# A change to a kernel

A Trainium2 kernel in raw Bass for eight cores. Each change is traced through the code before it is run; then its result is given, and at the end why.

## The inputs

From the reference program:

~~~python
D_MODEL = 1024
BATCH = 16
SEQ = 2048
DEPTH = 1
RET_HEADS = 4
RET_DK = 256
RET_DV = 512
RET_QK_W = RET_HEADS * RET_DK
RET_V_W = RET_HEADS * RET_DV
RET_CHUNK = 128
ROPE_BASE = 10000.0
POOL_WINDOWS = (2, 4, 8, 16)
POOL_GROUPS = 4
POOL_GROUP_W = 256
POOL_W = POOL_GROUPS * POOL_GROUP_W
IN_SIZES = (RET_QK_W, RET_QK_W, RET_V_W, RET_V_W, POOL_W, D_MODEL, D_MODEL)
IN_W = sum(IN_SIZES)
D_FF = 2816
N_MOD = 9
EPS = 1e-6
def setup_inputs(seed: int = 0) -> dict:
    key = jax.random.key(seed)
    ks = jax.random.split(key, 20)
    f = jnp.float32
    def nrm(k, shape, s):
        return jax.random.normal(k, shape, f) * s
    L, D = DEPTH, D_MODEL
    return {
        "x": nrm(ks[0], (BATCH, SEQ, D), 1.0),
        "c": nrm(ks[1], (BATCH, D), 1.0),
        "ada_w": nrm(ks[2], (L, D, N_MOD * D), 0.5 * D ** -0.5),
        "ada_b": nrm(ks[3], (L, N_MOD * D), 0.01),
        "norm_ffn1": 1.0 + nrm(ks[4], (L, D), 0.02),
        "ffn1_w13": nrm(ks[5], (L, D, 2 * D_FF), D ** -0.5),
        "ffn1_w2": nrm(ks[6], (L, D_FF, D), D_FF ** -0.5),
        "norm_mix": 1.0 + nrm(ks[7], (L, D), 0.02),
        "w_in": nrm(ks[8], (L, D, IN_W), D ** -0.5),
        "ret_gn_w": 1.0 + nrm(ks[9], (L, RET_V_W), 0.02),
        "w_ret_branch": nrm(ks[10], (L, RET_V_W, D), RET_V_W ** -0.5),
        "pool_lin": nrm(ks[11], (L, POOL_GROUPS, POOL_GROUP_W, POOL_GROUP_W), POOL_GROUP_W ** -0.5),
        "pool_scale": 1.0 + nrm(ks[12], (L, POOL_W), 0.1),
        "w_pool_branch": nrm(ks[13], (L, POOL_W, D), POOL_W ** -0.5),
        "w_out": nrm(ks[14], (L, D, D), D ** -0.5),
        "norm_ffn2": 1.0 + nrm(ks[15], (L, D), 0.02),
        "ffn2_w13": nrm(ks[16], (L, D, 2 * D_FF), D ** -0.5),
        "ffn2_w2": nrm(ks[17], (L, D_FF, D), D_FF ** -0.5),
        "norm_final": 1.0 + nrm(ks[18], (D,), 0.02),
    }
~~~

## The kernel

This version passes the check below. Parts that the changes do not touch are left out, as marked.

~~~python
import numpy as np
from contextlib import ExitStack
import concourse.bass as bass
import concourse.mybir as mybir
from concourse.bass_utils import run_bass_kernel_spmd
F32 = mybir.dt.float32
BF16 = mybir.dt.bfloat16
U8 = mybir.dt.uint8
AF = mybir.ActivationFunctionType
ALU = mybir.AluOpType
NCORES = 8
D = 1024
SEQ = 2048
BPC = 2
T = 512
NT = SEQ // T
NTILES = BPC * NT
# ... lines 18 to 24 left out
def _consts():
    half = 128
    inv = (1.0 / (10000.0 ** (np.arange(half, dtype=np.float32) / half))).astype(np.float32)
# ... lines 28 to 31 left out
    cs = np.stack([cosT.reshape(128, NT, T), sinT.reshape(128, NT, T)], axis=0).transpose(2, 1, 0, 3)
# ... lines 33 to 46 left out
    cst = np.concatenate([ident, mask.reshape(128, 512), kdec, epst, rcfix.reshape(128, 64)], axis=1).astype(np.float32)
    cdec = [float(np.exp(lg[h] * 128.0)) for h in range(4)]
    return np.ascontiguousarray(cs), cst, cdec
C_ID, C_MASK, C_KDEC, C_EPS, C_RC, C_END = 0, 128, 640, 644, 648, 712
V_GN, V_PS, V_FIN = 104, 120, 96
class Fill:
    def __init__(self, seq, bank, use):
        self.seq, self.bank, self.use = seq, bank, use
        self.full = seq + 1
        self.free = use + 1
class Banks:
# ... lines 58 to 62 left out
    def take(self, *key, bank=None):
# ... lines 64 to 66 left out
        elif bank == "high":
# ... lines 68 to 76 left out
def build_program():
    cs_np, cst_np, cdec = _consts()
    nc = bass.Bass("TRN2", target_bir_lowering=False)
    def din(name, shape, dt=F32):
        return nc.dram_tensor(name, list(shape), dt, kind="ExternalInput").ap()
# ... lines 82 to 85 left out
    w13_d = [din("ffn1_w13", [11, 4, 128, 1024]), din("ffn2_w13", [11, 4, 128, 1024])]
    w2_d = [din("ffn1_w2", [8, 4, 128, 704]), din("ffn2_w2", [8, 4, 128, 704])]
    win_d = din("w_in", [18, 4, 128, 1024])
    wr_d = din("w_ret", [8, 128, 16, 128])
    pl_d = din("pool_lin_t", [128, 4, 2, 256])
    wp_d = din("w_pool", [4, 128, 2, 1024])
    wo_d = din("w_out", [2, 4, 128, 1024])
    cs_d = din("cossin", [NT, 128, 2, T])
    cst_d = din("cst", [128, C_END])
    out_d = nc.dram_tensor("out", [NTILES, 128, 8, T], F32, kind="ExternalOutput").ap()
    def scr(name, shape):
        return nc.dram_tensor(name, list(shape), BF16, kind="Internal").ap()
    s13 = [scr("s13_0", [11, 128, 4096]), scr("s13_1", [11, 128, 4096])]
    s2 = [scr("s2_0", [8, 128, 2816]), scr("s2_1", [8, 128, 2816])]
    sin_s = scr("s_in", [18, 128, 4096])
    sr = scr("s_r", [8, 128, 16, 128])
    sp_s = scr("s_p", [2, 128, 4096])
    so_s = scr("s_o", [2, 128, 4096])
    xs_d = nc.dram_tensor("x_between", [NTILES, 128, 8, T], F32, kind="Internal").ap()
# ... lines 105 to 108 left out
    def sb(off, shape, dt):
# ... lines 110 to 114 left out
        elif len(shape) == 3:
            ap = ap.rearrange("p (a b c) -> p a b c", a=shape[0], b=shape[1])
        return ap
    def psf(f, c0=0, c1=512):
        return pst[f.bank][:, c0:c1]
    def psh(f, c0=0, c1=1024):
        return pst[f.bank][:, :].bitcast(BF16)[:, c0:c1]
    stF = sb(32768, (4, 2, 512), F32)
    stB = sb(49152, (4, 2, 512), BF16)
    hT = [sb(57344, (8, 512), BF16), sb(65536, (8, 512), BF16)]
    cosv = sb(73728, (512,), F32)
    sinv = sb(75776, (512,), F32)
    cossin = sb(73728, (2, 512), F32)
    cst = sb(77824, (C_END,), F32)
# ... lines 129 to 133 left out
    Asc = sb(M0 + 1664, (3, 2, 8), F32)
# ... lines 135 to 150 left out
    xT = [sb(0, (8, 512), F32), sb(16384, (8, 512), F32), sb(32768, (8, 512), F32), ar(16384, (8, 512), F32)]
# ... lines 152 to 163 left out
    plT = sb(73728, (4, 2, 256), BF16)
# ... lines 165 to 171 left out
    rsd = ar(57344, (512,), F32)
# ... lines 173 to 175 left out
    v_tok = ar(16384, (4, 2048), BF16)
    sgT = ar(32768, (16, 512), BF16)
    rtmp = [[ar(32768 + 8192 * j + 2048 * i, (512,), F32) for i in range(4)] for j in range(2)]
    kd = ar(49152, (4, 256), BF16)
    S_sb = [ar(51200, (512,), BF16), ar(52224, (512,), BF16)]
# ... lines 181 to 189 left out
    def sem(name):
        return es.enter_context(nc.semaphore(name))
    full = sem("psum_full")
    free = [sem(f"bank_free{i}") for i in range(8)]
# ... lines 194 to 196 left out
    s_mods = sem("mod_scales")
    s_ada = [sem(f"ada_buffer{i}") for i in range(6)]
    s_ad = sem("ada_product")
# ... lines 200 to 203 left out
    s_plT = sem("pool_lin_loaded")
# ... lines 205 to 209 left out
    for name, n in (("w13_0", 11), ("w2_0", 8), ("in", 18), ("o", 2), ("w13_1", 11), ("w2_1", 8)):
# ... lines 211 to 213 left out
    s_xs = [[sem(f"x{j}_half{i}_stored") for i in range(2)] for j in range(4)]
    s_cs = sem("cos_sin_loaded")
    s_out = sem("out_stored")
    s_sq = sem("squares")
    s_sum = sem("squares_added")
    s_rsd = sem("rms_reciprocal")
    s_xn = sem("x_normed")
    s_h = sem("h_written")
# ... lines 222 to 228 stand in the diff
    s_vq = sem("head_var_eps")
    s_sq4 = sem("head_std")
    s_rcp = sem("head_reciprocal")
    s_rs4 = sem("head_scale")
# ... lines 233 to 242 left out
    ps = Banks()
    stages = ([("J", p) for p in range(NTILES // 2)] + [("M", t) for t in range(NTILES)]
              + [("F", t) for t in range(NTILES)])
    def early_norm(kind, t):
        return (t - 1, 3) if kind == "F" and t else None
    def late_norms(kind, t):
        if kind == "J":
            return [(2 * t + 2, 0), (2 * t + 3, 0)] if t < 3 else [(0, 1)]
        if kind == "M":
# ... lines 252 to 262 left out
    def normed_at(j, dc):
        return xT[2 + j[0]][:, dc, :] if job[j] < 2 else tmpn[dc % 2]
    def up_order(p):
        first = [(0, 0), (1, 0), (0, 1), (1, 1)] if p == 0 else []
        return first + [(blk, j) for blk in range(len(first) // 2, 11) for j in range(2)]
# ... lines 268 to 283 left out
    for kind, t in stages:
        if kind in "JF":
            l = 0 if kind == "J" else 1
            for blk in range(11):
                loads.append(((t, f"w13_{l}", blk), rows(s13[l][blk], 8), (8, 512)))
            for ds in range(8):
                loads.append(((t, f"w2_{l}", ds), rows(s2[l][ds], NS), (NS, 128)))
        else:
            for blk in range(18):
                loads.append(((t, "in", blk), rows(sin_s[blk], 8), (8, 512)))
            for blk in range(4):
                loads.append(((t, "r", blk), sr[2 * blk:2 * blk + 2].rearrange("h p e c -> p h e c"), (2, 16, 128)))
            for blk in range(2):
                loads.append(((t, "p", blk), rows(sp_s[blk], 8), (8, 512)))
            for blk in range(2):
# ... lines 299 to 315 stand in the diff
    ada_before = [max([i for i in range(j) if ada_buffer[i] == ada_buffer[j]], default=None) for j in range(72)]
    ada_loads = {}
    for j in range(16, 72):
        ada_loads.setdefault(ada_block[ada_before[j]] + 5 if ada_before[j] >= 16 else 0, []).append(j)
    ada_use = [ada_buffer[:j].count(ada_buffer[j]) for j in range(72)]
    @block.tensor
    def _(e):
        def begin(*key, bank=None):
            f = ps.take(*key, bank=bank)
            if f.use:
                e.wait_ge(free[f.bank], f.use)
# ... lines 327 to 333 left out
        def evacuated(*key):
            f = ps[key]
            e.wait_ge(free[f.bank], f.free)
        def norm_sum(j):
            f = begin("norm", *j)
            if j in by_pe:
                for dc in range(8):
                    e.wait_ge(s_sq, 8 * job[j] + dc + 1)
                    i = e.matmul(psf(f), lhsT=onesb, rhs=sq[:, dc, :], start=dc == 0, stop=dc == 7)
            else:
                e.wait_ge(s_sum, 7 * nth_sum[j] + 7)
                i = e.matmul(psf(f), lhsT=onesb, rhs=sqsumb, start=True, stop=True)
            i.then_inc(full, 1)
        def up(t, l, blk, w, sl):
            s = 2 * blk + sl
            for half in range(2):
                f = begin("up", t, l, s, half)
                for dc in range(8):
                    if s == 0 and half == 0:
                        e.wait_ge(s_h, 8 * nth_norm[t, 2 * l] + dc + 1)
                    c0 = half * 256 + sl * 128
                    i = e.matmul(psf(f), lhsT=w[:, dc, c0:c0 + 128], rhs=hT[t % 2][:, dc, :], start=dc == 0, stop=dc == 7)
                i.then_inc(full, 1)
            return f
        def down(t, l, ds, w, hidden):
            f = begin("down", t, l, ds)
            for s in range(NS):
                if ds == 0:
                    evacuated("up", t, l, s, 1)
                i = e.matmul(psf(f), lhsT=w[:, s, :], rhs=hidden(s), start=s == 0, stop=s == NS - 1)
            i.then_inc(full, 1)
            return f
        def fold_pool(g):
            e.wait_ge(s_wps, 2 * g + 2)
            if g == 0:
                e.wait_ge(s_plT, 16)
            for cc in range(2):
                for n in range(2):
                    f = begin("fold", g, cc, n)
                    for jj in range(2):
                        i = e.matmul(psf(f), lhsT=plT[:, g, jj, cc * 128:(cc + 1) * 128],
                                     rhs=wpb[:, jj, n * 512:(n + 1) * 512], start=jj == 0, stop=jj == 1)
                    i.then_inc(full, 1)
        def ffn_pair(p):
            late = late_norms("J", p)
            for n, (blk, j) in enumerate(up_order(p)):
                w = weights(p, "w13_0", blk)
# ... lines 381 to 386 left out
                done_with(p, "w13_0", blk, f)
            for ds in range(8):
                w = weights(p, "w2_0", ds)
                for j in range(2):
# ... lines 391 to 397 stand in the diff
            early, late = early_norm("F", t), late_norms("F", t)
            for blk in range(11):
                w = weights(t, "w13_1", blk)
                for sl in range(2):
# ... lines 402 to 404 left out
                done_with(t, "w13_1", blk, f)
            for ds in range(8):
                w = weights(t, "w2_1", ds)
                f = down(t, 1, ds, w, lambda s: hid[:, s, :])
                done_with(t, "w2_1", ds, f)
                if ds == 0 and late:
                    norm_sum(late[0])
        def mixer(t):
            h = hT[t % 2]
            held = {}
            def project(name, i, blk0, bank=None):
# ... lines 416 to 419 left out
                for dc in range(8):
                    if name == "q" and i == 0:
                        e.wait_ge(s_h, 8 * nth_norm[t, 1] + dc + 1)
                    m = e.matmul(psf(f), lhsT=held[name][:, dc, i % 4 * 128:(i % 4 + 1) * 128], rhs=h[:, dc, :],
                                 start=dc == 0, stop=dc == 7)
                m.then_inc(full, 1)
# ... lines 426 to 431 stand in the diff
                for fc in range(8):
                    m = e.transpose(psh(f, fc * 128, (fc + 1) * 128), kT[:, fc, c * 128:(c + 1) * 128], identb)
                m.then_inc(full, 1)
            def scores(c, bank):
                f = begin("score", t, c, bank=bank)
                cs = slice(c * 128, (c + 1) * 128)
                for hd in range(4):
                    for fi in range(2):
                        fc = 2 * hd + fi
                        m = e.matmul(psf(f, hd * 128, (hd + 1) * 128), lhsT=kT[:, fc, cs], rhs=qT[:, fc, cs],
                                     start=fi == 0, stop=fi == 1)
                m.then_inc(full, 1)
            def heads_out(c):
                k = 4 * t + c
                for hd in range(4):
                    f = begin("o", t, c, hd, bank=hd)
                    if hd == 0:
# ... lines 449 to 464 stand in the diff
                    f = begin("st", t, c, hd, dc, bank="high")
                    e.matmul(psf(f), lhsT=kd[:, hd, dc * 128:(dc + 1) * 128],
                             rhs=v_tok[:, c, hd * 512:(hd + 1) * 512], start=True, stop=True).then_inc(full, 1)
            def heads_transposed(c, u, bank):
                f = begin("ot", t, c, u, bank=bank)
                for hd in (2 * u, 2 * u + 1):
                    evacuated("o", t, c, hd)
                    for e4 in range(4):
                        k = 4 * (hd - 2 * u) + e4
                        m = e.transpose(psh(f, k * 128, (k + 1) * 128), on_t[c % 2][:, hd, e4 * 128:(e4 + 1) * 128],
# ... lines 475 to 480 left out
            for nb in range(4):
                w = weights(t, "in", 4 + nb)
                for c in range(4):
                    f = begin("v", t, 4 * nb + c)
                    for dc in range(8):
                        m = e.matmul(psf(f), lhsT=h[:, dc, c * 128:(c + 1) * 128], rhs=w[:, dc, :],
# ... lines 487 to 489 left out
                if nb == 0:
                    norm_sum(late_norms("M", t)[0])
# ... lines 492 to 521 left out
            for blk in range(4):
                w = weights(t, "r", blk)
                for dl in range(2):
# ... lines 525 to 527 left out
                    for ec in range(16):
                        m = e.matmul(psf(f), lhsT=w[:, dl, ec, :], rhs=sgT[:, ec, :], start=ec == 0, stop=ec == 15)
                    m.then_inc(full, 1)
                done_with(t, "r", blk, f)
            for blk in range(2):
                w = weights(t, "p", blk)
                for dl in range(4):
                    f = begin("yp", t, 4 * blk + dl)
                    for kc in range(8):
                        if blk == 0 and dl == 0 and kc % 2 == 0:
                            if t % NT:
                                e.wait_ge(s_pd, 4 * t + kc // 2 + 1)
                            else:
                                e.wait_ge(s_pf, 4 * (t // NT) + kc // 2 + 1)
                        m = e.matmul(psf(f), lhsT=w[:, kc, dl * 128:(dl + 1) * 128], rhs=pooledT[:, kc, :],
# ... lines 543 to 545 left out
            for blk in range(2):
                w = weights(t, "o", blk)
                for dl in range(4):
                    f = begin("wo", t, 4 * blk + dl)
                    for kc in range(8):
                        if blk == 0 and dl == 0:
                            e.wait_ge(s_mg, 8 * t + kc + 1)
                        m = e.matmul(psf(f), lhsT=w[:, kc, dl * 128:(dl + 1) * 128], rhs=merged[:, kc, :],
# ... lines 554 to 558 left out
        for kind, t in stages:
            if kind == "J":
                ffn_pair(t)
            elif kind == "M":
# ... lines 563 to 567 left out
    def _(e):
        at = 0
        def ring_load():
# ... lines 571 to 574 left out
            if t == 0:
# ... lines 576 to 578 left out
                elif name == "p":
# ... lines 580 to 584 left out
        def ada_load(j):
            if ada_use[j]:
                e.wait_ge(s_ad, 2 * ada_before[j] + 2)
            e.dma_start(out=adab[ada_buffer[j]], in_=adaw_d[j]).then_inc(s_ada[ada_buffer[j]], 16)
        def wr_load(i):
            if i:
                e.wait_ge(s_wrs, i)
            else:
                e.wait_ge(s_ad, 2 * 72)
            e.dma_start(out=wrf, in_=wr_d[i]).then_inc(s_wrl, 16)
        def wr_store(i):
            e.wait_ge(s_wrs, i + 1)
            e.dma_start(out=sr[i], in_=wrb[i % 2]).then_inc(s_wrst[i % 2], 16)
        def wp_load(g):
            if g:
                e.wait_ge(s_wps, 2 * g)
            else:
                e.wait_ge(s_wrs, 8)
            e.dma_start(out=wpf, in_=wp_d[g]).then_inc(s_wpl, 16)
        def fold_store(g):
            for cc in range(2):
                kc = 2 * g + cc
                for n in range(2):
                    f = ps["fold", g, cc, n]
                    e.wait_ge(free[f.bank], f.free)
                e.dma_start(out=sp_s[:, :, kc * 512:(kc + 1) * 512].rearrange("b p c -> p b c"),
                            in_=wfold[:, cc, :].rearrange("p (b c) -> p b c", b=2)).then_inc(s_wfst, 16)
        def x_load(j, half):
            t, n = j
            b = xbuf(j)
            if n == 2 and t >= 2:
                e.wait_ge(s_fo, 8 * nth_final[t - 2, 3] + 4 * half + 4)
            elif x_use(j) > 1:
                e.wait_ge(s_xs[b][half], 16 * (x_use(j) - 1))
            if n:
                e.wait_ge(s_xs[xbuf((t, n - 1))][half], 16 * x_use((t, n - 1)))
            src = xs_d if n else x_d
            e.dma_start(out=xT[b][:, 4 * half:4 * half + 4, :], in_=src[t][:, 4 * half:4 * half + 4, :]).then_inc(
                s_x[b][half], 16)
        def x_store(j, half):
            t, n = j
            b = xbuf(j)
            f = ps["wo", t, 4 * half + 3] if n else ps["down", t, 0, 4 * half + 3]
            e.wait_ge(free[f.bank], f.free)
            e.dma_start(out=xs_d[t][:, 4 * half:4 * half + 4, :], in_=xT[b][:, 4 * half:4 * half + 4, :]).then_inc(
                s_xs[b][half], 16)
        def beside(k, n):
            kind, t = stages[k]
            before = stages[k - 1] if k else None
            if before and before[0] == "J" and n in (0, 4):
                for j in range(2):
                    x_store((2 * before[1] + j, 0), n // 4)
            if before and before[0] == "M" and n in (3, 4):
                x_store((before[1], 1), n - 3)
            if before and before[0] == "F":
# ... lines 640 to 642 left out
                if n in (10, 12):
                    for j in late_norms(kind, t):
                        x_load(j, (n - 10) // 2)
            elif n in (5, 6):
                for j in late_norms(kind, t):
                    x_load(j, n - 5)
            if kind == "J":
# ... lines 650 to 688 stand in the diff
                    ring_load()
                beside(k, n)
        for dc in range(8):
            store(NTILES - 1, dc)
        e.wait_ge(s_out, 16 * 8 * NTILES)
    @block.scalar
    def _(e):
        def square(j, dc):
# ... lines 697 to 701 left out
            e.activation(out=sq[:, dc, :] if j in by_pe else sqf[dc % 3], in_=xT[xbuf(j)][:, dc, :], func=AF.Square, bias=0.0,
                         scale=1.0).then_inc(s_sq, 1)
# ... lines 704 to 707 left out
        def root(j):
            f = ps[("norm",) + j]
            if job[j]:
# ... lines 711 to 713 left out
                else:
                    e.wait_ge(s_xn, 8 * nth_norm[before] + 8)
            e.wait_ge(full, f.full)
            e.activation(out=rsd, in_=psf(f), func=AF.Sqrt, bias=EPS, scale=1.0).then_inc(free[f.bank], 1)
# ... lines 718 to 723 stand in the diff
            f = ps["up", t, l, s, 0]
            e.wait_ge(full, f.full)
            if last:
                g = ps[last]
                e.wait_ge(free[g.bank], g.free)
            e.activation(out=dst, in_=psf(f), func=AF.Silu, bias=0.0, scale=1.0).then_inc(free[f.bank], 1)
        def folded(g):
# ... lines 731 to 734 left out
            for cc in range(2):
                for n in range(2):
                    f = ps["fold", g, cc, n]
                    e.wait_ge(full, f.full)
                    e.copy(out=wfold[:, cc, n * 512:(n + 1) * 512], in_=psf(f)).then_inc(free[f.bank], 1)
        def ffn_pair(p):
            late = late_norms("J", p)
            done = []
            for n, (blk, j) in enumerate(up_order(p)):
                for sl in range(2):
                    step, t, s = 2 * n + sl, 2 * p + j, 2 * blk + sl
                    silu(t, 0, s, sa2[step % 2], done[step - 2] if step >= 2 else None)
                    done.append(("up", t, 0, s, 1))
                    if p == 0 and step == 1:
                        root((1, 0))
                    if p == 0 and step in (2, 3):
                        for dc in range(4 * step - 8, 4 * step - 4):
                            affine((1, 0), dc)
                    if 20 <= step < 28:
                        square_next(late[0], step - 20)
                    if step == 33:
                        root(late[0])
                    if 34 <= step < 42 and len(late) > 1:
                        square_next(late[1], step - 34)
            if late[0][1] == 1:
                e.wait_ge(s_mods, 3)
            for q in range(16):
                f = ps["down", 2 * p + q % 2, 0, q // 2]
                e.wait_ge(full, f.full)
# ... lines 764 to 770 stand in the diff
                        root(late[1])
                    if 7 <= q < 11:
                        affine(late[1], 2 * q - 14)
                        affine(late[1], 2 * q - 13)
        def ffn(t):
# ... lines 776 to 782 left out
            for ds in range(8):
                if late and ds:
                    affine(late[0], ds - 1)
                if late and ds == 7:
                    affine(late[0], 7)
                f = ps["down", t, 1, ds]
                e.wait_ge(free[f.bank], f.free)
                square((t, 3), ds)
                if late and ds == 0:
                    root(late[0])
        def mixer(t):
            late = late_norms("M", t)[0]
            for dc in range(8):
                square_next(late, dc)
            if t == 0:
                for half in range(2):
                    e.wait_ge(s_xs[3][half], 16 * 2)
            for i in range(16):
# ... lines 801 to 803 left out
                e.copy(out=v_tok[:, c, nb * 512:(nb + 1) * 512], in_=psf(f)).then_inc(free[f.bank], 1)
                if i == 5:
                    root(late)
                if i >= 8:
                    if late == (0, 2) and i == 8:
                        e.wait_ge(s_mods, 5)
                    affine(late, i - 8)
            def gate(i):
                f = ps["g", t, i]
                e.wait_ge(full, f.full)
                e.activation(out=sgT[:, i, :], in_=psf(f), func=AF.Silu, bias=0.0, scale=1.0).then_inc(free[f.bank], 1)
            def pool_in(i):
# ... lines 816 to 820 left out
                e.copy(out=U[g % 2][:, i % 2, 16:528], in_=psf(f)).then_inc(free[f.bank], 1)
            def sigmoid(name, dst, i):
                f = ps[name, t, i]
                e.wait_ge(full, f.full)
                e.activation(out=dst[:, i, :], in_=psf(f), func=AF.Sigmoid, bias=0.0, scale=1.0).then_inc(
                    free[f.bank], 1)
            def fill(c, i):
                if c < 2:
                    gate(8 * c + i)
                elif 2 <= i < 6:
# ... lines 831 to 833 left out
            def head_norm(c, hd):
# ... lines 835 to 839 left out
                e.activation(out=on_t[c % 2][:, hd, :], in_=psf(f), func=AF.Identity, scale=rs4[:, hd:hd + 1],
                             bias=nb4[:, hd:hd + 1]).then_inc(free[f.bank], 1)
            for c in range(4):
# ... lines 843 to 845 left out
                e.activation(out=sq4, in_=vq4, func=AF.Sqrt, bias=0.0, scale=1.0).then_inc(s_sq4, 1)
# ... lines 847 to 857 left out
        e.activation(out=cb_flat, in_=cb_flat, func=AF.Silu, bias=0.0, scale=1.0).then_inc(s_cact, 1)
        for dc in range(8):
            square_next((0, 0), dc)
        root((0, 0))
        e.wait_ge(s_mods, 1)
        for dc in range(8):
            affine((0, 0), dc)
        for dc in range(8):
            square_next((1, 0), dc)
        for kind, t in stages:
            if kind == "J":
                ffn_pair(t)
            elif kind == "M":
# ... lines 871 to 875 left out
    def _(e):
# ... lines 877 to 885 left out
        def recip(j):
            f = ps[("norm",) + j]
            e.wait_ge(free[f.bank], f.free)
            e.reciprocal(out=rsd, in_=rsd).then_inc(s_rsd, 1)
        def final(j, dc):
            if dc == 0:
                e.wait_ge(s_rsd, job[j] + 1)
                if nth_final[j]:
                    e.wait_ge(s_out, 16 * 8 * nth_final[j])
            e.scalar_tensor_tensor(out=ofin[:, dc, :], in0=xT[xbuf(j)][:, dc, :], scalar=vecT[:, V_FIN + dc:V_FIN + dc + 1],
                                   in1=rsd, op0=ALU.mult, op1=ALU.mult).then_inc(s_fo, 1)
        def ada(j):
            buf = ada_buffer[j]
            e.wait_ge(s_ada[buf], 16 * (ada_use[j] + 1))
            for b in range(BPC):
                n = 2 * j + b
                if n >= 2:
                    e.wait_ge(s_ad, n - 1)
                e.scalar_tensor_tensor(out=junk[b], in0=adab[buf], scalar=1.0, in1=cb[:, b, :], op0=ALU.mult,
                                       op1=ALU.mult, accum_out=modR[:, b, j:j + 1]).then_inc(s_ad, 1)
# ... lines 906 to 908 left out
            e.wait_ge(s_ad, 2 * j + 2)
            e.tensor_tensor(out=modT[:, :, 8 * i:8 * i + 8], in0=modR[:, :, 8 * i:8 * i + 8],
                            in1=vecT[:, 8 * i:8 * i + 8].unsqueeze(1).broadcast_to([128, 2, 8]),
                            op=ALU.add).then_inc(s_ms, 1)
            e.wait_ge(s_ms, i + 1)
            if i % 3 == 1:
                e.scalar_tensor_tensor(out=Asc[:, n, :, :], in0=modT[:, :, 8 * i:8 * i + 8], scalar=1.0,
                                       in1=vecT[:, 72 + 8 * n:80 + 8 * n].unsqueeze(1).broadcast_to([128, 2, 8]),
                                       op0=ALU.add, op1=ALU.mult).then_inc(s_mods, 1)
            elif i % 3 == 2:
                e.tensor_scalar(out=Gsc[:, n, :, :], in0=modT[:, :, 8 * i:8 * i + 8],
                                scalar1=0.5 if n != 1 else 1.0, scalar2=None, op0=ALU.mult).then_inc(s_mods, 1)
        def scale_w_ret(i):
# ... lines 922 to 924 left out
            e.tensor_tensor(out=wrb[i % 2], in0=wrf, in1=vecT[:, V_GN:V_GN + 16].unsqueeze(2).broadcast_to([128, 16, 128]),
                            op=ALU.mult).then_inc(s_wrs, 1)
        def scale_w_pool(g):
            e.wait_ge(s_wpl, 16 * (g + 1))
            if g:
                f = ps["fold", g - 1, 1, 1]
                e.wait_ge(full, f.full)
            else:
                e.wait_ge(s_wrst[0], 16 * 4)
            for jj in range(2):
                e.tensor_scalar(out=wpb[:, jj, :], in0=wpf[:, jj, :],
                                scalar1=vecT[:, V_PS + 2 * g + jj:V_PS + 2 * g + jj + 1],
                                scalar2=None, op0=ALU.mult).then_inc(s_wps, 1)
        def product(t, l, s, silu, dst):
            f, g = ps["up", t, l, s, 0], ps["up", t, l, s, 1]
            e.wait_ge(free[f.bank], f.free)
            e.wait_ge(full, g.full)
            e.tensor_tensor(out=dst, in0=silu, in1=psf(g), op=ALU.mult).then_inc(free[g.bank], 1)
        def residual(t, l, ds):
            x = xT[xbuf((t, 2 * l))]
            f = ps["down", t, l, ds]
            e.wait_ge(full, f.full)
            e.scalar_tensor_tensor(out=x[:, ds, :], in0=psf(f), scalar=Gsc[:, 2 * l, t // NT, ds:ds + 1], in1=x[:, ds, :],
                                   op0=ALU.mult, op1=ALU.add).then_inc(free[f.bank], 1)
        def ffn_pair(p):
            late = late_norms("J", p)
            def between(step):
                if ada_at(p, step) is not None:
# ... lines 953 to 960 stand in the diff
                    product(2 * p + j, 0, s, sa2[step % 2], hid2[j][s])
                    if p == 0 and step == 1:
                        recip((1, 0))
                    if 20 <= step < 28:
                        add_square(late[0], step - 20)
                    if step == 34:
                        recip(late[0])
                    if 34 <= step < 42 and len(late) > 1:
                        add_square(late[1], step - 34)
                    between(step)
            if p == 0:
                e.wait_ge(s_mods, 2)
# ... lines 973 to 977 left out
        def ffn(t):
# ... lines 979 to 987 left out
            for ds in range(8):
                residual(t, 1, ds)
                if late and ds == 0:
                    recip(late[0])
                if ds and t + 1 < NTILES:
                    add_square((t, 3), ds - 1)
            if t + 1 < NTILES:
                add_square((t, 3), 7)
        def rope(t, name, j):
            for hd in range(4):
# ... lines 998 to 1001 left out
                if n >= 2:
                    e.wait_ge(s_ro, 2 * (n - 1))
                e.tensor_tensor(out=r[0], in0=psf(f1), in1=cosv, op=ALU.mult)
                e.tensor_tensor(out=r[1], in0=psf(f2), in1=sinv, op=ALU.mult).then_inc(s_rt, 1)
                e.tensor_tensor(out=r[2], in0=psf(f1), in1=sinv, op=ALU.mult).then_inc(free[f1.bank], 1)
                e.tensor_tensor(out=r[3], in0=psf(f2), in1=cosv, op=ALU.mult).then_inc(free[f2.bank], 1)
                if name == "k":
                    for dc in ((), (0, 1), (2, 3), (4, 5, 6, 7))[hd]:
                        add_square(late_norms("M", t)[0], dc)
        def mixer(t):
# ... lines 1012 to 1022 stand in the diff
                    free[f.bank], 1)
            def head_stats(c):
                k = 4 * t + c
                def aggregate(hd):
                    e.wait_ge(s_bs, 4 * k + hd + 1)
                    e.bn_aggr(out=mv[:, hd, :], in_=st6[:, hd, :]).then_inc(s_bn, 1)
                for hd in range(4):
                    f = ps["o", t, c, hd]
                    e.wait_ge(full, f.full)
                    e.bn_stats(out=st6[:, hd, :], in_=psf(f)).then_inc(s_bs, 1)
# ... lines 1033 to 1038 left out
                e.tensor_tensor(out=vq4, in0=mv[:, :, 1], in1=cst[:, C_EPS:C_EPS + 4], op=ALU.add).then_inc(s_vq, 1)
            def head_scales(c):
                k = 4 * t + c
                e.wait_ge(s_sq4, k + 1)
                if k:
                    f = ps["o", t, c - 1, 3] if c else ps["o", t - 1, 3, 3]
                    e.wait_ge(free[f.bank], f.free)
                e.reciprocal(out=rs4, in_=sq4).then_inc(s_rcp, 1)
                e.wait_ge(s_rcp, k + 1)
                e.scalar_tensor_tensor(out=nb4, in0=mv[:, :, 0], scalar=-1.0, in1=rs4, op0=ALU.mult,
# ... lines 1049 to 1064 stand in the diff
                e.tensor_copy(out=stB[:, hd, :, :], in_=stF[:, hd, :, :]).then_inc(s_stb, 1)
            def gated(c, u):
                f = ps["ot", t, c, u]
                sg = sgT[:, 8 * u:8 * u + 8, c * 128:(c + 1) * 128]
                if c == 0:
                    g = ps["g", t, 8 * u + 7]
                    e.wait_ge(free[g.bank], g.free)
                e.wait_ge(full, f.full)
                e.tensor_tensor(out=sg, in0=psh(f).rearrange("p (a b) -> p a b", a=8), in1=sg, op=ALU.mult).then_inc(
                    free[f.bank], 1)
            def pooled(g):
                w = WINDOWS[g]
                e.wait_ge(s_pw, 4 * t + g + 1)
                e.scalar_tensor_tensor(out=pooledT[:, 2 * g:2 * g + 2, :], in0=ptmp[g % 2][:, :, 16:528], scalar=1.0 / w,
                                       in1=U[g % 2][:, :, 16:528], op0=ALU.mult, op1=ALU.subtract).then_inc(s_pd, 1)
            e.wait_ge(s_cs, 16 * (t + 1))
            rope(t, "q", 0)
            rope(t, "k", 1)
            recip(late_norms("M", t)[0])
# ... lines 1084 to 1108 left out
            for i in range(8):
# ... lines 1110 to 1112 left out
                e.wait_ge(free[g.bank], g.free)
                e.tensor_tensor(out=t2[:, i, :], in0=psf(f), in1=sig_ar[:, i, :], op=ALU.mult).then_inc(free[f.bank], 1)
            for i in range(8):
# ... lines 1116 to 1118 left out
                e.wait_ge(free[g.bank], g.free)
                if i >= 2:
                    e.wait_ge(s_mg, 8 * t + i - 1)
                if i == 0:
                    g = ps["yr", t, 7]
                    e.wait_ge(free[g.bank], g.free)
                e.tensor_tensor(out=t1[i % 2], in0=psf(f), in1=sig_ap[:, i, :], op=ALU.mult).then_inc(free[f.bank], 1)
                e.wait_ge(free[f.bank], f.free)
                e.tensor_tensor(out=merged[:, i, :], in0=t1[i % 2], in1=t2[:, i, :], op=ALU.add).then_inc(s_mg, 1)
            for ds in range(8):
                f = ps["wo", t, ds]
                e.wait_ge(full, f.full)
                e.scalar_tensor_tensor(out=x[:, ds, :], in0=psf(f), scalar=Gsc[:, 1, b, ds:ds + 1], in1=x[:, ds, :],
                                       op0=ALU.mult, op1=ALU.add).then_inc(free[f.bank], 1)
        e.wait_ge(s_const, 48)
        e.tensor_copy(out=identb, in_=cst[:, C_ID:C_ID + 128]).then_inc(s_id, 1)
        e.memset(onesb, 1.0 / D).then_inc(s_id, 1)
# ... lines 1136 to 1143 stand in the diff
            elif kind == "M":
                mixer(t)
            else:
                ffn(t)
        recip((NTILES - 1, 3))
        for dc in range(8):
            final((NTILES - 1, 3), dc)
    @block.gpsimd
    def _(e):
        def conv(src, dst, name, blks):
# ... lines 1154 to 1172 stand in the diff
            for dc in range(8):
                if n >= 2:
                    e.wait_ge(s_h, 8 * n + dc - 1)
                e.tensor_tensor(out=normed_at(j, dc), in0=xT[xbuf(j)][:, dc, :], in1=rsd, op=ALU.mult).then_inc(s_xn, 1)
        def mixer(t):
            b, tt = t // NT, t % NT
            for j, dst in enumerate((qT, kT)):
                name = "qk"[j]
                for hd in range(4):
                    n = 4 * (2 * t + j) + hd
                    r = rtmp[n % 2]
                    e.wait_ge(s_rt, n + 1)
                    e.tensor_tensor(out=dst[:, 2 * hd, :], in0=r[0], in1=r[1], op=ALU.subtract).then_inc(s_ro, 1)
                    f2 = ps[name, t, 2 * hd + 1]
# ... lines 1187 to 1201 stand in the diff
            n_add = 0
            def halo_in(g):
                if g == 0:
                    e.wait_ge(s_h, 8 * nth_norm[late_norms("M", t)[0]] + 8)
                if g >= 2:
                    e.wait_ge(s_pd, 4 * t + g - 1)
                    if tt == 0:
                        e.wait_ge(s_pf, 4 * b + g - 1)
                if t:
                    e.wait_ge(s_us, 4 * (t - 1) + g + 1)
# ... lines 1212 to 1218 stand in the diff
                e.wait_ge(free[f.bank], f.free)
                e.wait_ge(s_uh, 4 * t + g + 1)
                e.tensor_copy(out=Uh[:, 2 * g:2 * g + 2, :], in_=Ug[:, :, 512:528]).then_inc(s_us, 1)
                cur = Ug
# ... lines 1223 to 1241 left out
                if tt == 0:
# ... lines 1243 to 1245 left out
                    fix = cst[:, C_RC + g * 16:C_RC + (g + 1) * 16].unsqueeze(1).broadcast_to([128, 2, 16])
                    e.tensor_tensor(out=t16, in0=cur[:, :, 16:32], in1=fix, op=ALU.mult).then_inc(s_pfx, 1)
                    e.wait_ge(s_pfx, 4 * b + g + 1)
                    e.wait_ge(s_pd, 4 * t + g + 1)
                    e.tensor_tensor(out=pooledT[:, 2 * g:2 * g + 2, 0:16], in0=t16, in1=Ug[:, :, 16:32],
                                    op=ALU.subtract).then_inc(s_pf, 1)
# ... lines 1252 to 1273 stand in the diff
    return nc, (cs_np, cst_np)
_CACHE = {}
def kernel(x, c, ada_w, ada_b, norm_ffn1, ffn1_w13, ffn1_w2, norm_mix, w_in, ret_gn_w, w_ret_branch, pool_lin,
           pool_scale, w_pool_branch, w_out, norm_ffn2, ffn2_w13, ffn2_w2, norm_final):
# ... lines 1278 to 1280 left out
    nc, (cs, cst) = _CACHE["nc"]
# ... lines 1282 to 1294 left out
    shared = {
# ... lines 1296 to 1302 left out
        "cossin": cs, "cst": cst,
# ... lines 1304 to 1315 left out
~~~

## The check

Each version is built for the chip and then run in the instruction-level simulator with its race detector on. The run must end, and the outputs must be finite and agree with the reference within bounds. A version can fail by a data race, a semaphore race, a deadlock, NaN or inf, wrong values, a read of memory that it has not written, or a refusal by the build. The simulator fills memory that was never written with NaN and refuses most reads of bytes that still belong to an earlier tile.

## Change 1, to the kernel above

~~~diff
--- before.py
+++ after.py
@@ -222,7 +222,6 @@
     s_fo = sem("final_written")
     s_rt = sem("rope_products")
     s_ro = sem("rope_out")
-    s_zero = sem("state_zeroed")
     s_stb = sem("state_bf16")
     s_bs = sem("head_bn_stats")
     s_bn = sem("head_stats")
@@ -299,17 +298,21 @@
                 loads.append(((t, "o", blk), rows(so_s[blk], 8), (8, 512)))
     slot_of = {key: i for i, (key, _, _) in enumerate(loads)}
     used_up_to = {}
+    def copies(k, hd):
+        return 4 * (k - k // 16) + hd + 1
     def shift(n, b, dc):
         return modT[:, b, 3 * n * 8 + dc:3 * n * 8 + dc + 1]
     def ada_at(p, step):
         first = 16 if p == 0 else 24 * p
-        if p < 3 and step % 5 == 3 and step < 40:
+        if p == 0 and step % 4 == 0 and 8 <= step < 40:
+            return first + step // 4 - 2
+        if p in (1, 2) and step % 5 == 3 and step < 40:
             return first + step // 5
         if p in (1, 2) and step >= 44:
             return first + 8 + step - 44
         return None
     def wret_at(p, step):
-        return step // 4 if p == 3 and step % 4 == 3 and step < 32 else None
+        return step // 5 if p == 3 and step % 5 == 3 and step < 40 else None
     ada_buffer = [j % 6 if j < 16 else j % 2 for j in range(72)]
     ada_block = {ada_at(p, step): 19 * p + (step // 4 if step < 44 else 11 + (step - 44) // 2)
                  for p in range(3) for step in range(60)}
@@ -391,7 +394,7 @@
                     f = down(2 * p + j, 0, ds, w, lambda s: hid2[j][s])
                     if ds == 0 and j == 0 and len(late) > 1:
                         norm_sum(late[1])
-                    if p == 3 and j == 0 and ds % 2 == 0:
+                    if p == 3 and j == 1 and ds % 2 == 0:
                         fold_pool(ds // 2)
                 done_with(p, "w2_0", ds, f)
         def ffn(t):
@@ -426,6 +429,8 @@
                 if i % 4 == 3:
                     done_with(t, "in", blk, f)
             def k_tokens(c, bank):
+                if (4 * t + c) % 16 == 15:
+                    return
                 f = begin("kt", t, c, bank=bank)
                 if c == 0:
                     e.wait_ge(s_ro, 16 * (t + 1))
@@ -449,16 +454,17 @@
                         evacuated("score", t, c)
                         if c == 0:
                             evacuated("v", t, 15)
-                            e.wait_ge(s_zero, 2 * (t // NT + 1))
-                    e.matmul(psf(f), lhsT=S_sb[c % 2][:, hd * 128:(hd + 1) * 128],
-                             rhs=v_tok[:, c, hd * 512:(hd + 1) * 512], start=True, stop=False)
-                    for dc in range(2):
-                        if k and dc == 0:
-                            e.wait_ge(s_stb, 4 * (k - 1) + hd + 1)
+                    m = e.matmul(psf(f), lhsT=S_sb[c % 2][:, hd * 128:(hd + 1) * 128],
+                                 rhs=v_tok[:, c, hd * 512:(hd + 1) * 512], start=True, stop=k % 16 == 0)
+                    for dc in range(2 if k % 16 else 0):
+                        if dc == 0:
+                            e.wait_ge(s_stb, copies(k - 1, hd))
                         m = e.matmul(psf(f), lhsT=qT[:, 2 * hd + dc, c * 128:(c + 1) * 128], rhs=stB[:, hd, dc, :],
                                      start=False, stop=dc == 1)
                     m.then_inc(full, 1)
             def state_add(c, hd):
+                if (4 * t + c) % 16 == 15:
+                    return
                 if hd == 0:
                     evacuated("kt", t, c)
                 for dc in range(2):
@@ -650,39 +656,45 @@
                 for j in ada_loads.get(19 * t + n, []):
                     ada_load(j)
                 if t == 3:
-                    if 4 <= n < 12:
-                        wr_load(n - 4)
-                    if 5 <= n < 13:
-                        wr_store(n - 5)
-                    if n in (13, 15, 17, 18):
-                        wp_load({13: 0, 15: 1, 17: 2, 18: 3}[n])
-                    if n in (17, 18):
-                        fold_store(n - 17)
-            if kind == "M" and t == 0 and n in (1, 3):
-                fold_store(2 + n // 2)
+                    for i in range(8):
+                        if n == (4 if i == 0 else (5 * i - 2) // 4 + 5):
+                            wr_load(i)
+                        if n == (5 * i + 3) // 4 + 5:
+                            wr_store(i)
+                    if n in (14, 16, 18):
+                        wp_load(n // 2 - 7)
+                    if n == 17:
+                        fold_store(0)
+            if kind == "M" and t == 0:
+                if n == 1:
+                    wp_load(3)
+                if n in (0, 2, 4):
+                    fold_store(1 + n // 2)
+                if n == 3:
+                    f = ps["fold", 3, 1, 1]
+                    e.wait_ge(full, f.full)
+                    e.dma_start(out=cossin, in_=cs_d[0]).then_inc(s_cs, 16)
         def store(t, dc):
             e.wait_ge(s_fo, 8 * nth_final[t, 3] + dc + 1)
             e.dma_start(out=out_d[t][:, dc, :], in_=ofin[:, dc, :]).then_inc(s_out, 16)
         for o, i in ((cb_flat, c_d.partition_broadcast(128)), (cst, cst_d), (vecT, vecs_d)):
             e.dma_start(out=o, in_=i).then_inc(s_const, 16)
-        for j in range(6):
+        for j in range(4):
             ada_load(j)
         for half in range(2):
             x_load((0, 0), half)
-        for j in range(6, 16):
+        for j in range(4, 14):
             ada_load(j)
         ring_load()
+        for j in range(14, 16):
+            ada_load(j)
         for half in range(2):
             x_load((1, 0), half)
         ring_load()
         for k, (kind, t) in enumerate(stages):
-            if kind == "M":
-                if t:
-                    e.wait_ge(s_rt, 8 * t)
-                    e.wait_ge(s_ro, 16 * t)
-                else:
-                    f = ps["fold", 3, 1, 1]
-                    e.wait_ge(full, f.full)
+            if kind == "M" and t:
+                e.wait_ge(s_rt, 8 * t)
+                e.wait_ge(s_ro, 16 * t)
                 e.dma_start(out=cossin, in_=cs_d[t % NT]).then_inc(s_cs, 16)
             for n in range(26 if kind == "M" else 19):
                 if k or n >= 2:
@@ -718,6 +730,10 @@
         def affine(j, dc):
             t, n = j
             e.wait_ge(s_xn, 8 * nth_norm[j] + dc + 1)
+            if j == (0, 0):
+                e.activation(out=hT[0][:, dc, :], in_=normed_at(j, dc), func=AF.Identity, scale=1.0,
+                             bias=shift(0, 0, dc)).then_inc(s_h, 1)
+                return
             e.activation(out=hT[t % 2][:, dc, :], in_=normed_at(j, dc), func=AF.Identity, scale=Asc[:, n, t // NT, dc:dc + 1],
                          bias=shift(n, t // NT, dc)).then_inc(s_h, 1)
         def silu(t, l, s, dst, last):
@@ -764,7 +780,7 @@
                 if q < 4:
                     affine(late[0], 2 * q)
                     affine(late[0], 2 * q + 1)
-                if p == 3 and q % 4 == 1:
+                if p == 3 and q % 4 == 2:
                     folded(q // 4)
                 if len(late) > 1:
                     if q == 5:
@@ -953,8 +969,8 @@
                     ada(ada_at(p, step))
                 if wret_at(p, step) is not None:
                     scale_w_ret(wret_at(p, step))
-                if p == 3 and step in (40, 47, 51, 55):
-                    scale_w_pool((40, 47, 51, 55).index(step))
+                if p == 3 and step in (43, 48, 52, 56):
+                    scale_w_pool((43, 48, 52, 56).index(step))
             for n, (blk, j) in enumerate(up_order(p)):
                 for sl in range(2):
                     step, s = 2 * n + sl, 2 * blk + sl
@@ -1012,11 +1028,12 @@
             b = t // NT
             x = xT[t % 2]
             def decayed_keys(c):
-                f = ps["kt", t, c]
-                e.wait_ge(full, f.full)
-                e.tensor_tensor(out=kd, in0=psh(f).rearrange("p (a b) -> p a b", a=4),
-                                in1=cst[:, C_KDEC:C_KDEC + 4].unsqueeze(2).broadcast_to([128, 4, 256]),
-                                op=ALU.mult).then_inc(free[f.bank], 1)
+                if (4 * t + c) % 16 != 15:
+                    f = ps["kt", t, c]
+                    e.wait_ge(full, f.full)
+                    e.tensor_tensor(out=kd, in0=psh(f).rearrange("p (a b) -> p a b", a=4),
+                                    in1=cst[:, C_KDEC:C_KDEC + 4].unsqueeze(2).broadcast_to([128, 4, 256]),
+                                    op=ALU.mult).then_inc(free[f.bank], 1)
                 f = ps["score", t, c]
                 e.wait_ge(full, f.full)
                 e.tensor_tensor(out=S_sb[c % 2], in0=psf(f), in1=cst[:, C_MASK:C_MASK + 512], op=ALU.mult).then_inc(
@@ -1049,16 +1066,25 @@
                                        op1=ALU.mult).then_inc(s_rs4, 1)
             def state(c, hd):
                 k = 4 * t + c
+                if k % 16 == 15:
+                    return
                 for dc in range(2):
                     f = ps["st", t, c, hd, dc]
                     e.wait_ge(full, f.full)
-                    if c == 0 and hd == 0 and dc == 0:
-                        e.wait_ge(s_zero, 2 * (b + 1))
-                    if k:
-                        e.wait_ge(s_stb, 4 * (k - 1) + hd + 1)
+                    if k % 16 == 0:
+                        if k:
+                            e.wait_ge(s_stb, copies(k - 2, hd))
+                        else:
+                            for half in range(2):
+                                e.wait_ge(s_xs[2][half], 16 * 2)
+                        e.tensor_copy(out=stF[:, hd, dc, :], in_=psf(f)).then_inc(free[f.bank], 1)
+                        continue
+                    e.wait_ge(s_stb, copies(k - 1, hd))
                     e.scalar_tensor_tensor(out=stF[:, hd, dc, :], in0=stF[:, hd, dc, :], scalar=cdec[hd], in1=psf(f),
                                            op0=ALU.mult, op1=ALU.add).then_inc(free[f.bank], 1)
             def state_copy(c, hd):
+                if (4 * t + c) % 16 == 15:
+                    return
                 for dc in range(2):
                     f = ps["st", t, c, hd, dc]
                     e.wait_ge(free[f.bank], f.free)
@@ -1136,8 +1162,14 @@
         e.wait_ge(s_cact, 1)
         for j in range(16):
             ada(j)
-            if j == 10:
+            if j == 7:
                 recip((0, 0))
+        for dc in range(8):
+            if dc == 0:
+                e.wait_ge(s_mods, 1)
+                e.wait_ge(s_rsd, 1)
+            e.scalar_tensor_tensor(out=normed_at((0, 0), dc), in0=xT[0][:, dc, :], scalar=Asc[:, 0, 0, dc:dc + 1], in1=rsd,
+                                   op0=ALU.mult, op1=ALU.mult).then_inc(s_xn, 1)
         for kind, t in stages:
             if kind == "J":
                 ffn_pair(t)
@@ -1154,19 +1186,13 @@
             for blk in blks:
                 e.dma_start(out=dst[blk].rearrange("p (q r) -> p q r", q=4),
                             in_=src[blk].rearrange("q p r -> p q r")).then_inc(s_conv[name, blk], 16)
-        def cast_for_mixer(i):
-            if i < 18:
-                conv(win_d, sin_s, "in", [i])
-            elif i == 18:
-                e.wait_ge(s_ad, 2 * 72)
-                e.dma_start(out=plT, in_=pl_d).then_inc(s_plT, 16)
+        def cast_at(i):
+            if i < 2:
+                conv(wo_d, so_s, "o", [i])
+            elif i < 13:
+                conv(w13_d[1], s13[1], "w13_1", [i - 2])
             elif i < 21:
-                conv(wo_d, so_s, "o", [i - 19])
-        def cast_for_ffn2(i):
-            if i < 11:
-                conv(w13_d[1], s13[1], "w13_1", [i])
-            elif i < 19:
-                conv(w2_d[1], s2[1], "w2_1", [i - 11])
+                conv(w2_d[1], s2[1], "w2_1", [i - 13])
         def normed(j):
             n = nth_norm[j]
             e.wait_ge(s_rsd, job[j] + 1)
@@ -1187,15 +1213,8 @@
                     e.wait_ge(free[f2.bank], f2.free)
                     e.tensor_tensor(out=dst[:, 2 * hd + 1, :], in0=r[2], in1=r[3], op=ALU.add).then_inc(s_ro, 1)
             if tt == 0:
-                if t == 0:
-                    for half in range(2):
-                        e.wait_ge(s_xs[2][half], 16 * 2)
                 if t:
-                    e.wait_ge(s_stb, 16 * t)
-                    e.wait_ge(full, ps["o", t - 1, 3, 3].full)
                     e.wait_ge(s_us, 4 * t)
-                e.memset(stF, 0.0).then_inc(s_zero, 1)
-                e.memset(stB, 0.0).then_inc(s_zero, 1)
                 e.memset(Uh, 0.0).then_inc(s_uz, 1)
                 e.wait_ge(s_uz, b + 1)
             normed(late_norms("M", t)[0])
@@ -1212,7 +1231,7 @@
                 e.tensor_copy(out=U[g % 2][:, :, 0:16], in_=Uh[:, 2 * g:2 * g + 2, :]).then_inc(s_uh, 1)
             halo_in(0)
             halo_in(1)
-            cast_for_ffn2(3 * t)
+            cast_at(3 * t)
             for g, wdt in enumerate(WINDOWS):
                 Ug = U[g % 2]
                 f = ps["u", t, 2 * g + 1]
@@ -1252,22 +1271,26 @@
                 if g < 2:
                     halo_in(g + 2)
                 else:
-                    cast_for_ffn2(3 * t + g - 1)
-        conv(w13_d[0], s13[0], "w13_0", range(2))
+                    cast_at(3 * t + g - 1)
+        conv(w13_d[0], s13[0], "w13_0", [0])
+        e.wait_ge(s_ad, 2 * 5)
+        conv(w13_d[0], s13[0], "w13_0", [1])
         e.wait_ge(s_ad, 2 * 10)
         conv(w13_d[0], s13[0], "w13_0", range(2, 11))
         conv(w2_d[0], s2[0], "w2_0", range(8))
-        normed((0, 0))
         normed((1, 0))
         for kind, t in stages:
             if kind == "M":
                 mixer(t)
                 continue
-            if kind == "J" and t:
-                for i in range(8):
+            if kind == "J" and t in (1, 2):
+                for i in range(9):
                     blk, j = up_order(t)[2 * i]
                     e.wait_ge(full, ps["up", 2 * t + j, 0, 2 * blk, 1].full)
-                    cast_for_mixer(8 * t - 8 + i)
+                    conv(win_d, sin_s, "in", [9 * t - 9 + i])
+            if (kind, t) == ("J", 3):
+                e.wait_ge(s_ad, 2 * 72)
+                e.dma_start(out=plT, in_=pl_d).then_inc(s_plT, 16)
             for j in late_norms(kind, t):
                 normed(j)
     es.close()
~~~

### Trace

Step 1. Inventory of the diff.
- `s_zero` is dropped; `copies(k, hd)` is added.
- `ada_at` for pair 0 and `wret_at` move to other steps.
- `fold_pool` on TensorE goes from j 0 to j 1.
- `k_tokens`, `state_add`, `state`, `state_copy` and the `kt` half of `decayed_keys` are skipped at chunks 15 mod 16; `heads_out` omits the stB product at chunks 0 mod 16; `state` copies into stF there.
- Sync: new slots for `wr_load`, `wr_store`, `wp_load`, `fold_store`, the first cossin load and the start-up loads.
- ScalarE: affine (0,0) uses scale 1.0; `folded` runs at q 2, 6, 10, 14.
- VectorE: new `scale_w_pool` steps, `recip((0,0))` at j 7, and the normed product of (0,0).
- GpSimd: memsets of stF and stB and their waits go; casts are reordered.

Step 2. Does `copies` count the increments of s_stb? Chunks 0 to 14 copy 4 heads each, giving 60. For k=1 the wait is `copies(0,hd)` = hd+1. For k=15 it is `copies(14,hd)` = 57+hd. Chunk 15 adds nothing. Chunk 16 raises the count to 61+hd, and `copies(16,hd)` = 4*(16-1)+hd+1 = 61+hd, as k=17 needs. At k=16 `state` waits for `copies(14,hd)`, the last earlier copy that read stF. The last chunk, k=31, waits for `copies(30,hd)` = 4*29+hd+1 = 117+hd, also exact.

Step 3. Is stF or stB read before a write? At k=0 the `heads_out` matmul has `stop=k % 16 == 0` and the inner loop has range 0, so stB is unread; m is the first matmul, and `m.then_inc(full, 1)` fires once. `state` writes all of stF[hd,dc] by tensor_copy from PSUM, legal for VectorE, then `state_copy` fills stB before k=1 waits. stF shares 32768..49151 with xT[2]; the removed GpSimd wait on `s_xs[2]` reappears before the first copy for both halves at 32. Later heads on VectorE stand behind it.

Step 4. Do skipped fills leave a bank unreleased? At chunk 15, `kt` is neither begun nor released, and `st` is neither begun nor released. At chunk 16 the `st` release is on the tensor_copy. Each fill keeps one increment of full and one of free. Chunk 16's kd write waits on a `kt` fill that TensorE makes after the `st` matmuls of chunk 14; the PSUM page of the Trainium skill states that matmuls start and complete in program order. The `s_ro` wait sits at c 0, which is never skipped. The stB write of chunk 16 follows its `st` fill, hence after chunk 15's reads. Callers in left-out lines are not visible.

Step 5. Uh's memset lost the `s_xs[2]` wait. At t=0 it follows the rope loop, whose `e.wait_ge(s_rt, n + 1)` needs VectorE to be in the mixer, past all J work. At t=4 `s_us` at 16 remains. That closes the removed block.

Step 6. s_xn now has two incrementing engines. Can GpSimd's (1,0) increments meet a wait for (0,0)? GpSimd waits for `s_rsd` 2, from `recip((1,0))` at step 1 of pair 0. VectorE's product before it needs the up fills, which need s_h 8, which needs s_xn 8. So all eight VectorE increments precede GpSimd's first.

Step 7. Operands of the new product: `e.wait_ge(s_mods, 1)` covers Asc, set after ada(15) on VectorE; `e.wait_ge(s_rsd, 1)` covers rsd on the same engine, the wait the VectorE page asks for. xT[0] is loaded: recip waits root, root waits the norm fill, which waits squares of all eight slices. Output is xT[2], previously GpSimd's target at an earlier point. All operands are SBUF from partition 0. The affine adds `shift(0, 0, dc)`, ready by s_mods 1; the sum x·A·rsd+shift is the same value. rsd reuse by `root((1,0))` has its guard on s_xn partly printed: `8 * nth_norm[before] + 8`.

Step 8. Start-up cycle? Loads 0 to 3 have no wait, then x(0,0), then 4 and 5. Load 13 needs s_ad 16, that is ada(7), which precedes recip at j 7. Of the x loads, recip needs only x(0,0). Loads 14 and 15 need 18 and 20. The first ring load needs cast block 0, unguarded; block 1 needs s_ad 10, met by ada(4). No cycle on the printed lines; the ring's own waits are left out.

Step 9. `ada_at` for pair 0: steps 8, 12, ..., 36 give 16 to 23, eight products. Loads 16 and 17 are at 0; 18 at block 2+5=7 for use at step 16 (block 4); 23 at 12, used at step 36 (block 9). Is a load placed behind its use? Load 23 follows ada(21) at step 28, block 7; the same block+5 spacing holds, so sync only waits on work before step 36. Gsc is ready by `s_mods` 2 before step 44.

Step 10. `wret_at`: steps 3, 8, ..., 38. Loads at n = 4,5,7,8,9,10,12,13; stores at 5,7,8,9,10,12,13,14. At n=5 the loop runs store 0 (i=0) then load 1, which waits s_wrs 1. Load i lies five blocks after the block of product i-1, and product i is a later block. At n=14 store 7 precedes wp_load(0), which waits s_wrs 8.

Step 11. Pool chain, where a cycle is likeliest. wp_load 0,1,2 at n=14,16,18 and 3 at M n=1; scales at steps 43, 48, 52, 56 (q 4, 8, 12); folds after q 1, 5, 9, 13; folded at q 2, 6, 10, 14; stores at n=17, M0, M2, M4. If the ring holds four slots, n=16 waits the down of ds 1, n=18 ds 3, M0 ds 4, M1 ds 5, M2 ds 6. Fold 2 needs scale 2 after q 8, which needs wp_load(2), needing ds 3: done at q 7. folded(2) needs the store at M0, behind down q 9, whose increment precedes fold 2. scale 3 at q 12 needs M1, ds 5, done at q 11. folded(3) needs M2, ds 6, q 13. M0's x_store needs residuals up to q 7. A larger ring loosens all these. The slot count is left out.

Step 12. The first cossin load at M n=3 overwrites plT's 4096 bytes; `e.wait_ge(full, f.full)` on fold (3,1,1) covers the last plT read. s_cs still receives one 16 per tile, and rope waits for it. fold_store(3) at n=4 waits folded(3); wfold's later reuse is in left-out lines.

Step 13. Casts: pairs 1 and 2 cover `in` blocks 9t-9+i = 0..17, with up_order index at most 16 of 22. plT waits s_ad 144, complete by the end of pair 2. `cast_at` covers o 0,1, then w13_1 0..10 at i=2..12, w2_1 0..7 at 13..20; i runs to 23. The o blocks are cast at t=0 before the g=3 pooling, which needs only `in` weights, so the o loads at n=24, 25 do not hold it back.

Step 14. Weighing: no fault stands on the printed lines. The riskiest access is the first stF write over xT[2], closed by `e.wait_ge(s_xs[2][half], 16 * 2)`; next is the pool chain across the stage border, closed by the order of down before fold. The remaining doubt is ring depth and hidden aliases. The forecast is a pass.

Verdict before the run: it passes the check (chance of passing: 80 in 100).

### Result

The version passed the check. It also gave the right result on a Trainium2 chip.

## Why change 1 passed

A near version deadlocked:

~~~text
DeadlockException: Deadlock detected!
simulate(): machine quiescent with 5 timeline(s) still parked — deadlock:
  Core 0: PE waits for DVE, DVE waits for SP, SP waits for PE.
  Core 0: PE is stuck at I-5087 (EventSemaphore, just before kernel.py:377): w_pool_scaled (Sem127) is 6 and must be >= 8. DVE I-26608 (TensorScalarPtr, kernel.py:951) would add 1, but comes 2 instructions after I-26606, where DVE is stuck; 1 more instruction would add to it.
  Core 0: DVE is stuck at I-26606 (EventSemaphore, just before kernel.py:951): w_pool_loaded (Sem126) is 48 and must be >= 64. SP I-20924 (DMACopy, kernel.py:609) would add 16, but comes 19 instructions after I-20905, where SP is stuck.
[cut]
~~~

From that version to this one:

~~~diff
--- before.py
+++ after.py
@@ -671,4 +671,8 @@
                 if n in (0, 2, 4):
                     fold_store(1 + n // 2)
+                if n == 3:
+                    f = ps["fold", 3, 1, 1]
+                    e.wait_ge(full, f.full)
+                    e.dma_start(out=cossin, in_=cs_d[0]).then_inc(s_cs, 16)
         def store(t, dc):
             e.wait_ge(s_fo, 8 * nth_final[t, 3] + dc + 1)
@@ -689,11 +693,7 @@
         ring_load()
         for k, (kind, t) in enumerate(stages):
-            if kind == "M":
-                if t:
-                    e.wait_ge(s_rt, 8 * t)
-                    e.wait_ge(s_ro, 16 * t)
-                else:
-                    f = ps["fold", 3, 1, 1]
-                    e.wait_ge(full, f.full)
+            if kind == "M" and t:
+                e.wait_ge(s_rt, 8 * t)
+                e.wait_ge(s_ro, 16 * t)
                 e.dma_start(out=cossin, in_=cs_d[t % NT]).then_inc(s_cs, 16)
             for n in range(26 if kind == "M" else 19):
~~~

The place most likely to break is Sync's queue at the border between the last J stage and the first M stage. The first cossin load overwrites the 4096 bytes at 73728 that plT shares, so it must wait for the last fold: `e.wait_ge(full, f.full)` on `ps["fold", 3, 1, 1]`. That fold needs `scale_w_pool(3)`, which needs `wp_load(3)`. The change issues `wp_load(3)` on Sync at M, `n == 1`.

The near version kept the wait at the head of the M stage, ahead of the n loop and so ahead of `wp_load(3)`. Its message shows the rest. PE at I-5087 has w_pool_scaled at 6 and needs 8, the `2 * g + 2` of g = 3. DVE at I-26606 has w_pool_loaded at 48 and needs 64, the fourth load. The DMA that would add 16, I-20924, comes 19 instructions after I-20905, where SP is stuck. The printed part does not name SP's semaphore, but its first line says that SP waits for PE. In the near version's code the wait on the fold stands on SP ahead of `wp_load(3)`, and PE can make that fold only after that load, so SP cannot pass it; it is also the only wait that the diff to the passing version moves.

This version puts the same wait and load at `n == 3`, two slots after `wp_load(3)`, and leaves only `kind == "M" and t` at the stage head. The deciding rule comes from the code and the message: a queue that waits for a result must already have issued the load that result needs, where that load is on the same queue.

The trace in hindsight. The forecast was right. Step 11 decided it, by following `wp_load(3)` at M `n == 1` to scale 3 and fold 3. Step 12 put the cossin load at `n == 3` and closed the overwrite of plT, but it did not ask whether `wp_load(3)` is issued before that wait. This is the cycle the near version met; steps 11 and 12 together hold the facts for it.

Step 11 assumed four ring slots and said so. Step 9's "sync only waits on work before step 36" also depends on the ring depth, without saying so. Steps 7 and 12 leaned on left-out guards for rsd and wfold. The pass in the simulator shows that no deadlock or race was reported with the real depth and guards; the chip run showed the right result.

To carry over. When a load is moved later on an in-order queue, list every wait on that queue that now stands ahead of it, and check whether any of them depends, through other engines, on that same load.
